# A change to a kernel

A Trainium2 kernel in Tile. Each change is traced through the code before it is run; then its result is given, and at the end why.

## The inputs

From the reference program:

~~~python
D_MODEL = 1024
BATCH = 1
SEQ = 2048
DEPTH = 1
DEC_BATCH = 1
DEC_SEQ = 64
PAST_LEN = 1024
CHUNK = 64
D_POOL = D_MODEL // 2
N_POOL_GROUPS = 4
POOL_GROUP = D_POOL // N_POOL_GROUPS
POOL_WINDOWS = (2, 4, 8, 16)
POOL_BUF = max(POOL_WINDOWS) - 1
D_LSTM = D_MODEL - D_POOL
N_HEADS = 4
HEAD_DIM = D_LSTM // N_HEADS
D_MIX = D_POOL + D_LSTM
D_IN = D_POOL + 4 * D_LSTM + 2 * N_HEADS
D_FF = 2816
CONV_W = 3
CONV_BUF = CONV_W - 1
EPS = 1e-6
kernel_name = 'hymba_pool_mlstm_convffn_stream'
_drawn_inputs = setup_inputs
def setup_inputs(seed: int = 0) -> dict:
    key = jax.random.key(seed)
    ks = jax.random.split(key, 32)
    f32 = jnp.float32
    nrm = lambda k, s, sc: jax.random.normal(k, s, f32) * sc
    b_i = nrm(ks[0], (DEPTH, N_HEADS), 0.1)
    b_f = jnp.linspace(3.0, 6.0, N_HEADS, dtype=f32)[None, :] + nrm(ks[1], (DEPTH, N_HEADS), 0.1)
    return {
        'x_prompt': nrm(ks[2], (BATCH, SEQ, D_MODEL), 1.0),
        'x_sample': nrm(ks[3], (DEC_BATCH, DEC_SEQ, D_MODEL), 1.0),
        'state_pool': nrm(ks[4], (DEPTH, DEC_BATCH, POOL_BUF, D_POOL), 1.0),
        'state_mlstm_C': nrm(ks[5], (DEPTH, DEC_BATCH, N_HEADS, HEAD_DIM, HEAD_DIM), 0.1),
        'state_mlstm_n': nrm(ks[6], (DEPTH, DEC_BATCH, N_HEADS, HEAD_DIM), 0.1),
        'state_mlstm_m': jax.random.uniform(ks[7], (DEPTH, DEC_BATCH, N_HEADS), f32, 0.0, 1.0),
        'state_conv': nrm(ks[8], (DEPTH, DEC_BATCH, CONV_BUF, 2 * D_FF), 1.0),
        'c_prompt': nrm(ks[9], (BATCH, D_MODEL), 1.0),
        'c_sample': nrm(ks[10], (DEC_BATCH, D_MODEL), 1.0),
        'w_ada': nrm(ks[11], (DEPTH, D_MODEL, 6 * D_MODEL), 0.5 * D_MODEL ** -0.5),
        'b_ada': nrm(ks[12], (DEPTH, 6 * D_MODEL), 0.01),
        'g_norm1': 1.0 + nrm(ks[13], (DEPTH, D_MODEL), 0.05),
        'w_in': nrm(ks[14], (DEPTH, D_MODEL, D_IN), D_MODEL ** -0.5),
        'b_gate': jnp.concatenate([b_i, b_f], -1),
        'w_pool': nrm(ks[15], (DEPTH, N_POOL_GROUPS, POOL_GROUP, POOL_GROUP), POOL_GROUP ** -0.5),
        's_pool': 1.0 + nrm(ks[16], (DEPTH, D_POOL), 0.05),
        'g_head': 1.0 + nrm(ks[17], (DEPTH, D_LSTM), 0.05),
        'w_out': nrm(ks[18], (DEPTH, D_MIX, D_MODEL), D_MIX ** -0.5),
        'g_norm2': 1.0 + nrm(ks[19], (DEPTH, D_MODEL), 0.05),
        'w_up': nrm(ks[20], (DEPTH, D_MODEL, 2 * D_FF), D_MODEL ** -0.5),
        'w_conv': nrm(ks[21], (DEPTH, CONV_W, 2 * D_FF), CONV_W ** -0.5),
        'b_conv': nrm(ks[22], (DEPTH, 2 * D_FF), 0.01),
        'w_down': nrm(ks[23], (DEPTH, D_FF, D_MODEL), D_FF ** -0.5),
        'g_final': 1.0 + nrm(ks[24], (D_MODEL,), 0.05),
    }
def setup_inputs(seed=0):
    import zlib
    import numpy as np
    out = dict(_drawn_inputs(seed))
    spreads = {}
    factors = {'state_pool': 3.271,
     'state_mlstm_m': 7.52,
     's_pool': 5.561,
     'g_head': 8.0,
     'b_conv': 34.177,
     'state_conv': 4.354}
    for name, (base, spread) in spreads.items():
        noise = np.random.default_rng([zlib.crc32(name.encode()), seed]).standard_normal(out[name].shape)
        drawn = base * np.exp(spread * noise) if base else spread * noise
        out[name] = __import__('jax').numpy.asarray(drawn.astype(out[name].dtype))
    for name, factor in factors.items():
        out[name] = (out[name] * factor).astype(out[name].dtype)
    return out
~~~

## The kernel

This version passes the check below. Parts that the changes do not touch are left out, as marked.

~~~python
from contextlib import ExitStack
import numpy as np
import concourse.bass as bass
import concourse.tile as tile
from concourse import mybir
from concourse._compat import with_exitstack
F32 = mybir.dt.float32
F32R = mybir.dt.float32r
AF = mybir.ActivationFunctionType
ALU = mybir.AluOpType
PSUM = bass.MemoryType.PSUM
DRAM = bass.MemoryType.DRAM
P = 128
D = 1024
KD = D // P
TP, TS = 2048, 64
NTOK = TP + TS
GT = 512
NG = TP // GT
TMAX = GT + TS
# ... lines 21 to 24 left out
NE = 3
# ... lines 26 to 30 left out
NH = 4
VC = (256, 264)
# ... lines 33 to 41 left out
BN = ("B11", "B21", "T2", "T3", "B22", "T1", "T4")
V_G1, V_G2, V_GF, V_SP, V_GH = 0, 8, 16, 24, 28
V_BC, V_WC, V_BA, V_CP, V_SC = 32, 76, 208, 256, 272
NV = 360
# ... lines 46 to 49 left out
def tile_layer(ctx: ExitStack, tc: tile.TileContext, xT, vecs, cst, rst, rowv, w_mod, w_ada, w_qkou, w_v, w_pool,
               w_out, w_up, w_down, st_C, st_pool, yT, o_pool, o_C, o_m, o_conv):
    nc = tc.nc
    act, dve, pool, pe = nc.scalar, nc.vector, nc.gpsimd, nc.tensor
    cp = ctx.enter_context(tc.tile_pool(name="cp", bufs=1))
    wp = ctx.enter_context(tc.tile_pool(name="wp", bufs=WB))
    pd = ctx.enter_context(tc.tile_pool(name="pd", bufs=1))
    large, small, third = [ctx.enter_context(tc.tile_pool(name=nm, bufs=b, space=PSUM))
                           for nm, b in (("pl", 4), ("ps", 2), ("pt", 2))]
    turn = {"mm": [large] * 4, "m2": [small, small, third, third]}
    def bank(nm, shape=(P, 512)):
        q = turn[nm]
        q.append(q.pop(0))
        return q[-1].tile(list(shape), F32, tag="bank", name=nm)
    dr = ctx.enter_context(tc.tile_pool(name="dr", bufs=1, space=DRAM))
    def mm_ps():
        return bank("mm")
    def m2_ps():
        return bank("m2")
    rctx, actx = ExitStack(), ExitStack()
    fctx = ctx.enter_context(ExitStack())
    sp = rctx.enter_context(tc.tile_pool(name="sp", bufs=5, side="right"))
    mx = rctx.enter_context(tc.tile_pool(name="mx", bufs=KD, side="right"))
    hp = actx.enter_context(tc.tile_pool(name="hp", bufs=KD))
# ... lines 74 to 80 stand in the diff
            try:
                next(q[0])
                return
# ... lines 84 to 90 stand in the diff
    UE = 16 + GT + 16 + TS
    def big(tile):
        return tile.bitcast(F32).rearrange("p a t -> p (a t)")
    def beside(pool_of, tag, k):
        t = pool_of.tile([P, 2 * TMAX], F32R, tag=tag, name=f"{tag}{k}")
        return t.rearrange("p (a t) -> p a t", a=2)
    def gap(pool_of, n):
        pool.memset(pool_of.tile([P, n], F32, tag=f"gap{n}", name=f"gap{n}", bufs=1), 0.0)
    gap(mx, SET)
# ... lines 100 to 102 left out
    V = cp.tile([P, NV], F32, tag="V", name="V")
    nc.sync.dma_start(out=V, in_=vecs)
# ... lines 105 to 121 left out
    GH = cp.tile([P, NH], F32, tag="GH", name="GH")
# ... lines 123 to 126 left out
    def raw_tile():
        return wp.tile([P, WN], F32, tag="raw", name="raw", bufs=RB)
# ... lines 129 to 134 left out
    def ada(m, first):
# ... lines 136 to 138 left out
        def load(i):
            if first:
                if i % 2 == 0 and i < len(todo):
                    w = a1.tile([P, 4, 256], F32, tag="w4", name="w4", bufs=5).rearrange("p (a b) c -> p a (b c)", a=2)
                    for d in range(2):
                        got[i + d] = w[:, d]
                        tc.keep_in_program_order(nc.sync.dma_start(out=w[:, d], in_=src[i + d]))
            elif i < len(todo):
                got[i] = raw_tile()[:, :512]
                nc.sync.dma_start(out=got[i], in_=src[i])
        lead = 4 if first else 3
        for i in range(lead):
            load(i)
        yield
        accs = []
        for i, (j, k) in enumerate(todo):
            if k == 0:
                acc = [a1.tile([P, 512], F32, tag="acc", name="acc", bufs=4) for _ in range(2)]
                accs += acc
            w = got.pop(i)
            for s in range(2):
                if k == 0:
                    dve.tensor_scalar(out=acc[s], in0=w, scalar1=CA[:, k, s:s + 1], scalar2=None, op0=ALU.mult)
                else:
                    dve.scalar_tensor_tensor(out=acc[s], in0=w, scalar=CA[:, k, s:s + 1], in1=acc[s],
                                             op0=ALU.mult, op1=ALU.add)
            load(i + lead)
            yield
        yield
        pt = m2_ps()
        for c, acc in enumerate(accs):
            pe.matmul(pt[32 * c:32 * c + 32, :], ones[:, 0:32], acc, start=True, stop=True)
        MR = scr()
# ... lines 172 to 174 left out
        pt = m2_ps()
        for n in range(4):
            pe.transpose(pt[:, n * P:(n + 1) * P], MR[:, n * P:(n + 1) * P], ident)
        for j in range(2):
            bia = V[:, V_BA + m * 8 + 4 * j:V_BA + m * 8 + 4 * j + 4]
# ... lines 180 to 185 left out
    def scale_cols(G, v0, m, k0, n):
        dve.scalar_tensor_tensor(out=G[:, k0:k0 + n], in0=MOD[:, m, k0:k0 + n], scalar=1.0,
                                 in1=V[:, v0 + k0:v0 + k0 + n].unsqueeze(2).broadcast_to([P, n, 2]),
                                 op0=ALU.add, op1=ALU.mult)
# ... lines 190 to 192 left out
    for g in range(NG):
# ... lines 194 to 197 left out
        o.blks = [(0, 256), (256, 576)] if o.last else [(0, GT)]
        o.segs = [(0, GT, 0)] + ([(GT, TMAX, 1)] if o.last else [])
        o.chunks = [(c * P, P, 0) for c in range(4)] + ([(GT, TS, 1)] if o.last else [])
        o.tsegs = [(0, 4, P, 0)] + ([(4, 5, TS, 1)] if o.last else [])
        o.pieces = []
        for bi, (lo, hi) in enumerate(o.blks):
            for (a, b, s) in o.segs:
                l, h = max(lo, a), min(hi, b)
                if l < h:
                    o.pieces.append((bi, l - lo, h - lo, l, h, s))
        groups.append(o)
# ... lines 209 to 214 stand in the diff
        out = []
        for c in (0, n // 2):
            w = n // 2
            new = (key, c) not in place_of
            kept = hl_kept[place_of.setdefault((key, c), len(place_of)), :, :, :w]
            out.append((src[:, c:c + w], w, OUT, kept) if new else (kept, w, WHOLE, None))
        return out
    for g in range(NG):
        rows = [[halves((hv, kh), w_v[hv][kh], 4 * VC[hv]) for kh in (0, 1)] for hv in (1, 0)]
        for kh in (0, 1):
            stream += [u for two in zip(rows[0][kh], rows[1][kh]) for u in two] if g == 0 else []
        stream += [u for hv in rows for kh in hv for u in kh] if g else []
        for hd in range(NH):
            for b in (4, 8, 12):
                stream += halves(b + hd, w_qkou[b + hd], 1024)
# ... lines 230 to 236 stand in the diff
    KEPT = (WS2, WS1)
    def down_order(nf):
        out = [(n, k) for n in range(NE - 1) for k in range(nf - 2)] + [(n, nf - 2) for n in range(NE - 1)]
        out += [(NE - 1, k) for k in range(nf - 1)] + [(n, nf - 1) for n in range(NE)]
        return out + [(n, k) for n in range(NE, KD) for k in range(nf)]
    def up_unit(f, i):
        return w_up[NF + f if i > 1 else f, :, (i % 2) * 512:(i % 2) * 512 + 512]
    wsplit = dr.tile([NF, len(KEPT), P, 2, 512], F32, tag="wsplit", name="wsplit")
    def sum_unit(g, f, i):
# ... lines 246 to 249 left out
    for g in range(NFG):
        for (f0, f1_) in PARTS:
            late = []
            for f in range(f0, f1_):
                stream += [(up_unit(f, 0), 512), (up_unit(f, 1), 512)] + late
                stream += [sum_unit(g, f, i) for i in (WS2, WS3, WS4, WS1)]
# ... lines 256 to 259 left out
            for i, (n, k) in enumerate(order):
                if i == f1_ - f0 - 2:
                    stream += late
                c = f0 + k // 4 * 4
                if k % 4 == 0 or (n, c) not in seen:
                    seen.add((n, c))
                    d = min(c + 4, f1_)
                    stream.append((w_down[n, :, c * P:d * P], (d - c) * P, OUT, None, ends and n >= NE))
# ... lines 268 to 270 left out
    class Unit:
        state = 0
        w = raw = None
        def home(self):
            if self.stays:
                return pair_of(spare[0].tile([P, XT], F32R, tag="hx", name="wt", bufs=2 * len(BN)), 512, 512)
            return wt_tile(self.n)
    def issue():
        u = Unit()
        src, u.n, place, u.keep, u.stays = stream[pos[0]] + (OUT, None, False)[len(stream[pos[0]]) - 2:]
        u.at = pos[0]
        if place == OUT:
            u.raw = raw_tile()
            nc.sync.dma_start(out=u.raw[:, :u.n], in_=src)
        else:
# ... lines 286 to 289 left out
            else:
                u.raw = u.w.bitcast(F32)[:, 1]
                nc.sync.dma_start(out=u.raw[:, :u.n], in_=src)
        pos[0] += 1
        pend.append(u)
    def work_out(u, upto=2):
        if u.state == 0 and upto > 0:
            if u.w is None:
                u.w = u.home()
            act.activation(u.w[:, 0, :u.n], u.raw[:, :u.n], AF.Copy)
            u.state = 1
        if u.state == 1 and upto > 1:
            dve.tensor_tensor(out=u.w[:, 1, :u.n], in0=u.raw[:, :u.n], in1=u.w[:, 0, :u.n].bitcast(F32), op=ALU.subtract)
# ... lines 303 to 306 left out
    def pump():
        while True:
            for i, u in enumerate(pend[:ahead[1]]):
                if u.w is not None or live[0] < ahead[2] or u.stays:
                    work_out(u, 2 if i < ahead[1] - ahead[3] else 1)
            if (pos[0] >= len(stream) or len(pend) >= ahead[0] or live[0] >= ahead[2]
# ... lines 313 to 316 left out
    def get_unit():
        if not pend:
            issue()
        u = pend.pop(0)
# ... lines 321 to 323 left out
    class Row:
        def __init__(self):
            self.units = []
        def at(self, i):
# ... lines 328 to 332 left out
    HIGHS = ((0, 0), (1, 0), (0, 1))
    quiet = []
    def gemm(ps, W, mv, o, ks=None, order=None, late=None, ups=(1, 3, 4, 6)):
        order = order or list(range(len(mv)))
        ks = ks or order
        for k in ks:
            if late is not None and k == late:
                drain(0, 2)
            at = order.index(k)
            U = W.at(at // 4)
            for pi, (a, b) in enumerate(PASSES):
                for bi, (lo, hi) in enumerate(o.blks):
                    pe.matmul(ps[bi][:, :hi - lo], U[:, a, k % 4 * P:(k % 4 + 1) * P], mv[k][:, b, lo:hi],
                              start=(at == 0 and pi == 0), stop=(k == order[-1] and pi == 2))
            if at in (1, 2, 4, 6, 7):
                tick(0)
            if at in ups and not quiet:
                tick(4)
            if at in (1, 3, 5) and o.last and not spare:
                tick(1)
            if at in ((2, 5) if o.g else (4,)) and not quiet and not spare:
# ... lines 354 to 359 stand in the diff
            if next(gen, 0) == 0:
                bg[2].remove(gen)
    def hl_tile(k):
        return beside(hp, "hl", k)
    def mx_tile(k):
        return beside(mx, "mx", k)
    def split(dst, src, w):
        act.activation(dst[:, 0, :w], src, AF.Copy)
        dve.tensor_tensor(out=dst[:, 1, :w], in0=src, in1=dst[:, 0, :w].bitcast(F32), op=ALU.subtract)
    def sq_acc(ssum, src, T, first):
        if first:
            act.activation(ssum[:, :T], src, AF.Square)
        else:
            s = scr()
            act.activation(s[:, :T], src, AF.Square)
            dve.tensor_tensor(out=ssum[:, :T], in0=ssum[:, :T], in1=s[:, :T], op=ALU.add)
    def ssum_tile():
        return sp.tile([P, TMAX], F32, tag="ssum", name="ssum", bufs=1)
    def rstd_cols(sums, o, out):
        ps = m2_ps()
        for ti, (lo, n, s) in enumerate(o.chunks):
            for i, t in enumerate(sums):
                pe.matmul(ps[:n, ti:ti + 1], t[:, lo:lo + n], ones[:, 0:1], start=(i == 0), stop=(i == len(sums) - 1))
        for (a, b, n, s) in o.tsegs:
            dve.tensor_scalar(out=out[:n, a:b], in0=ps[:n, a:b], scalar1=1.0 / D, scalar2=EPS,
                              op0=ALU.mult, op1=ALU.add)
            pool.tensor_tensor(out=out[:n, a:b], in0=out[:n, a:b], in1=half[:n, :b - a], op=ALU.pow)
    def col_sums(pt, src, o, first, last):
        for ti, (lo, n, s) in enumerate(o.chunks):
# ... lines 389 to 391 left out
    def rstd_rows(ssum, o, out, pt=None):
        R = scr() if pt is None else fscr()
        if pt is None:
            pt = m2_ps()
# ... lines 396 to 401 left out
        pt = m2_ps()
# ... lines 403 to 406 left out
        for (a, b, n, s) in o.tsegs:
            dve.tensor_scalar(out=out[:n, a:b], in0=pv[:n, a:b, 0], scalar1=1.0 / D, scalar2=EPS,
                              op0=ALU.mult, op1=ALU.add)
            pool.tensor_tensor(out=out[:n, a:b], in0=out[:n, a:b], in1=half[:n, :b - a], op=ALU.pow)
    def bcast(rs, o, box):
        rb = sp.tile([P, TMAX], F32, tag="rb", name="rb", bufs=1)
        dg = scr()
        dh = sp.tile([P, TMAX], F32R, tag="scr", name="dh")
        dl = sp.tile([P, TMAX], F32R, tag="scr", name="dl")
        for (a, b, n, s) in o.tsegs:
# ... lines 417 to 419 left out
            dve.tensor_tensor(out=v, in0=ident[:n, :n].unsqueeze(1).broadcast_to([n, b - a, n]),
                              in1=rs[:n, a:b].unsqueeze(2).broadcast_to([n, b - a, n]), op=ALU.mult)
            act.activation(dh[:n, lo:lo + w], dg[:n, lo:lo + w], AF.Copy)
            dve.tensor_tensor(out=dl[:n, lo:lo + w], in0=dg[:n, lo:lo + w], in1=dh[:n, lo:lo + w].bitcast(F32),
                              op=ALU.subtract)
        yield
        yield
        for (a, b, n, s) in o.tsegs:
            lo = a * P
            w = (b - a) * n
            ps = m2_ps()
            pe.matmul(ps[:, :w], ones_r[:n, :], dh[:n, lo:lo + w], start=True, stop=False)
            pe.matmul(ps[:, :w], ones_r[:n, :], dl[:n, lo:lo + w], start=False, stop=True)
            act.activation(rb[:, lo:lo + w], ps[:, :w], AF.Copy)
        box.append(rb)
        yield
    def modulate(dst, x, k, rb, G, sh, o):
        t = scr()
        for (a, b, s) in o.segs:
            dve.scalar_tensor_tensor(out=t[:, a:b], in0=x[:, a:b], scalar=G[:, k, s:s + 1], in1=rb[:, a:b],
                                     op0=ALU.mult, op1=ALU.mult)
            act.activation(dst[:, 0, a:b], t[:, a:b], AF.Identity, bias=sh(k, s))
            dve.scalar_tensor_tensor(out=dst[:, 1, a:b], in0=t[:, a:b], scalar=sh(k, s),
                                     in1=dst[:, 0, a:b].bitcast(F32), op0=ALU.add, op1=ALU.subtract)
    x2d = dr.tile([KD, P, NTOK], F32, tag="x2d", name="x2d")
    h2d = dr.tile([KD, P, FT], F32, tag="h2d", name="h2d")
    Bd = dr.tile([len(BN), 4, P, 2, FH], F32, tag="Bd", name="Bd")
# ... lines 447 to 450 left out
    def load_x(k, o):
        x = scr()
        nc.sync.dma_start(out=x[:, :o.T], in_=xT[k, :, o.t0:o.t0 + o.T])
        return x
    def norm_apply(o, box, h):
        xs = [big(hl_tile(k)) for k in range(KD)]
        for k, x in enumerate(xs):
            nc.sync.dma_start(out=x[:, :o.T], in_=xT[k, :, o.t0:o.t0 + o.T])
        yield
        for k, x in enumerate(xs):
# ... lines 461 to 474 left out
    def outproj(o, mix, between):
# ... lines 476 to 479 left out
        for rows in [(0, 1)] + [(n,) for n in range(2, KD)]:
            xs = nx
            Ws = [Row() for _ in rows]
            pss = [[mm_ps() for _ in o.blks] for _ in rows]
            if len(rows) == 1:
                gemm(pss[0], Ws[0], mix, o, order=order, ups=(4,))
            else:
                for W, ps in zip(Ws, pss):
                    gemm(ps, W, mix, o, ks=order[:6], order=order)
                quiet.clear()
                for W, ps in zip(Ws, pss):
                    gemm(ps, W, mix, o, ks=order[6:], order=order, late=1)
            while squares and squares[0][0] < rows[0] - (rows[0] < KD - 1):
                n, t = squares.pop(0)
                col_sums(pt, t, o, n == 0, False)
            nx = [load_x(rows[-1] + 1, o)] if rows[-1] + 1 < KD else []
            for n, x, ps in zip(rows, xs, pss):
                for (bi, pa, pb, a, b, s) in o.pieces:
                    dve.scalar_tensor_tensor(out=x[:, a:b], in0=ps[bi][:, pa:pb], scalar=gt1(n, s), in1=x[:, a:b],
                                             op0=ALU.mult, op1=ALU.add)
                nc.sync.dma_start(out=x2d[n, :, o.t0:o.t0 + o.T], in_=x[:, :o.T])
            if rows[0] == 0:
# ... lines 502 to 504 left out
            for n, x in zip(rows, xs):
                if o.last:
                    t = scr() if n < KD - 1 else fscr("ssum")
# ... lines 508 to 511 left out
        bg[0].append(stat2(o, ssum, squares, pt))
# ... lines 513 to 522 left out
    def fscr(dt=F32):
        if dt in ("rb", "rbn", "ssum"):
            return spare[0].tile([P, FT], F32, tag=dt, name=dt)
        return spare[0].tile([P, FT], dt, tag="fscr", name="fscr", bufs=6)
# ... lines 527 to 529 left out
    class Sums:
        def __init__(self):
            self.tiles = {}
        def make(self, nm, j):
            t = spare[0].tile([P, XT], F32R, tag="hx", name="hx", bufs=2 * len(BN))
            t = t.rearrange("p (r t) -> p r t", t=XR)
            if nm == NUDGED and j == 1:
                self.tiles[nm, j] = [t[:, 0:2, :FH], t[:, 2:3, :FH], t[:, 3:4, NUDGE:NUDGE + FH]]
            else:
                self.tiles[nm, j] = [t[:, 0:2, :FH], t[:, 2:4, :FH]]
            return self.tiles[nm, j]
        def load(self, nm):
            for j in range(2):
                t = self.make(nm, j)
                r = 0
                for v in t:
                    b, n = r % 2, v.shape[1]
                    nc.sync.dma_start(out=v.bitcast(F32), in_=Bd[BN.index(nm), 2 * j + r // 2, :, b:b + n])
                    r += n
        def at(self, nm, kc, part):
# ... lines 550 to 553 left out
    def bcast_cols(rs, t0, w, box, scr, r0=0):
# ... lines 555 to 576 left out
        for lo in range(0, w, FH):
# ... lines 578 to 590 left out
    def norm_h(o, rows, scr):
        todo = [(t0, k) for t0 in (o.t0, o.t0 + FH) for k in range(KD)]
        xs = []
        def load(i):
            t0, k = todo[i]
            xs.append(rows[i % 10])
            nc.sync.dma_start(out=xs[i], in_=x2d[k, :, t0:t0 + FH])
# ... lines 598 to 608 left out
    def sums_of(xs, scr, put):
# ... lines 610 to 614 left out
        def parts(*ops):
# ... lines 616 to 618 left out
            for nm, src in ops:
                hi, lo, end = put(nm)
# ... lines 621 to 663 left out
    def norm_sums(o, B, scr):
        xs = {}
        def load(kc):
            xs[kc] = [scr(), scr()]
            for x, k in zip(xs[kc], (kc, kc + 4)):
                nc.sync.dma_start(out=x[:, :FT], in_=h2d[k])
        load(1)
        yield
        for kc in range(1, 4):
            if kc < 3:
                load(kc + 1)
            for i, _ in enumerate(sums_of(xs.pop(kc), scr, lambda nm: (B.at(nm, kc, 0), B.at(nm, kc, 1), lambda: None))):
                if kc > 1 and i % 2 == 1 and kc * 4 + i // 2 - 8 < len(BN):
                    nm = BN[kc * 4 + i // 2 - 8]
# ... lines 678 to 700 left out
    if True:
        a1 = actx.enter_context(tc.tile_pool(name="a1", bufs=1))
        a2 = actx.enter_context(tc.tile_pool(name="a2", bufs=2))
        C = a1.tile([P, NCST - P], F32, tag="C", name="C")
        RST = a1.tile([4, TMAX], F32, tag="RST", name="RST")
        def up_sums():
            def load(f, c):
                w = a1.tile([P, 4, 256], F32, tag="w4", name="w4", bufs=5)
                for i in range(2):
                    tc.keep_in_program_order(nc.sync.dma_start(out=w[:, 2 * i:2 * i + 2, :], in_=w_up[NF * i + f].rearrange(
                        "p (h c) -> p h c", h=2)[:, :, c:c + 256]))
                return w
# ... lines 713 to 748 left out
        def norm1(o, xs, box):
            ssum = ssum_tile()
            def load(k):
                if o.g == 1 and k < KD:
                    tc.keep_in_program_order(nc.sync.dma_start(out=xs[k], in_=xT[k, :, o.t0:o.t0 + o.T]))
# ... lines 754 to 918 left out
        WPO = a1.tile([P, 2, 512], F32R, tag="WPO", name="WPO")
# ... lines 920 to 934 left out
        def small_inputs(*pairs):
            for out, src in pairs:
                tc.keep_in_program_order(nc.sync.dma_start(out=out, in_=src))
# ... lines 938 to 974 left out
        def gate_rows(o, gt, cols):
# ... lines 976 to 1011 left out
            dve.tensor_tensor(out=cc[:4, :T], in0=ir[:4, :T], in1=b_[:4, :T], op=ALU.subtract)
            act.activation(R4[0:4, :T], cc[:4, :T], AF.Copy)
            r = ir
            for (a, b, n, s) in o.tsegs:
                lo, w, m0 = a * P, (b - a) * n, mo[s]
                dve.tensor_tensor(out=r[:4, lo:lo + w], in0=b_[:4, lo:lo + w], in1=M[:, m0:m0 + w], op=ALU.subtract)
                act.activation(R4[64:68, lo:lo + w], M[:, m0:m0 + w], AF.Copy, scale=-2.0)
# ... lines 1019 to 1025 left out
            act.activation(RHL[0:4, :T], r[:4, :T], AF.Copy)
            dve.tensor_tensor(out=RHL[32:36, :T], in0=r[:4, :T], in1=RHL[0:4, :T].bitcast(F32), op=ALU.subtract)
# ... lines 1028 to 1031 left out
            for (a, b, n, s) in o.tsegs:
                pt = m2_ps()
# ... lines 1034 to 1043 left out
            pb = m2_ps()
# ... lines 1045 to 1050 left out
        def evac(o, ps, dst, fn, **kw):
            for bi, (lo, hi) in enumerate(o.blks):
                act.activation(dst[:, lo:hi], ps[bi][:, :hi - lo], fn, **kw)
        def proj(o, h, ups=(1, 3, 4, 6)):
            W = Row()
            ps = [mm_ps() for _ in o.blks]
            gemm(ps, W, h, o, ups=ups)
            return ps
        def proj_qko(o, h):
            q = a2.tile([P, TMAX], F32, tag="q", name="q")
            evac(o, proj(o, h), q, AF.Copy)
            k = a2.tile([P, TMAX], F32, tag="k", name="k")
            evac(o, proj(o, h), k, AF.Copy, scale=HD ** -0.5)
            th = a2.tile([P, TMAX], F32, tag="th", name="th", bufs=1)
            evac(o, proj(o, h, (1, 3, 4, 6, 7)), th, AF.Tanh, scale=0.5)
            return q, k, th
        def lstm(o, hd, qko, va, cols, mix):
# ... lines 1068 to 1070 left out
            at = a2.tile([P, TMAX], F32, tag="at", name="at")
            kw = a2.tile([P, 5, P], F32, tag="kw", name="kw", bufs=1)
            nd = a2.tile([P, 5, 129], F32, tag="nd", name="nd")
            for (a, b, n, s) in o.tsegs:
                lo, w = a * P, (b - a) * n
                pr = m2_ps()
                pe.matmul(pr[:n, :w], E_r[:, hd:hd + 1].broadcast_to([P, n]), RHL[:, lo:lo + w], start=True, stop=True)
                for ti in range(a, b):
                    c0 = (ti - a) * n
                    act.activation(at[:n, ti * P:ti * P + n], pr[:n, c0:c0 + n], AF.Exp, bias=CL[:n, ti, 0, hd:hd + 1])
                v = at[:n, lo:lo + w].rearrange("p (t c) -> p t c", c=n)
# ... lines 1082 to 1084 left out
            for (a, b, n, s) in o.tsegs:
                lo, w = a * P, (b - a) * n
                pk = m2_ps()
                for ti in range(a, b):
                    pe.transpose(pk[:n, (ti - a) * P:(ti - a + 1) * P], k[:, ti * P:ti * P + n], ident)
                dve.tensor_tensor(out=kw[:n, a:b, :], in0=pk[:n, :(b - a) * P].rearrange("p (t c) -> p t c", c=P),
                                  in1=CL[:n, a:b, 3, hd:hd + 1].broadcast_to([n, b - a, P]), op=ALU.mult)
            if o.last:
                yield
            for (a, b, n, s) in o.tsegs:
                lo, w = a * P, (b - a) * n
                pq = m2_ps()
# ... lines 1097 to 1100 left out
                dve.tensor_tensor(out=at[:n, lo:lo + w], in0=at[:n, lo:lo + w], in1=pq[:n, :w], op=ALU.mult)
# ... lines 1102 to 1104 left out
            for (a, b) in ((0, 3), (3, len(o.chunks))):
# ... lines 1106 to 1109 left out
                for ti in range(a, b):
                    out = nx.get(ti)
                    if out is None:
                        out = st[ti + 1] = sm.tile([P, 129], F32, tag=f"st{ti}", name=f"st{ti}", bufs=1)
                    dve.scalar_tensor_tensor(out=out, in0=st[ti], scalar=GL[:, ti * 4 + hd:ti * 4 + hd + 1],
                                             in1=pv[:, ti - a, :], op0=ALU.mult, op1=ALU.add)
            yield
            sq = sm.tile([P, 5], F32, tag="sq", name="sq")
            for ti, (lo, n, s) in enumerate(o.chunks):
                pc = bank("m2", (P, 3, 129))
                pe.matmul(pc[:n, 1, :], q[:, lo:lo + n], st[ti], start=True, stop=True)
                pe.matmul(pc[:n, 0, :], at[:n, lo:lo + n], va[:n, ti, hd, :], start=True, stop=True)
                act.activation(nd[:n, ti, :], pc[:n, 0, :], AF.Copy)
                dve.scalar_tensor_tensor(out=nd[:n, ti, :], in0=pc[:n, 1, :], scalar=CL[:n, ti, 1, hd:hd + 1],
                                         in1=nd[:n, ti, :], op0=ALU.mult, op1=ALU.add)
                jk = sm.tile([P, P], F32, tag="jk", name="jk", bufs=1)
                act.activation(jk[:n, :], nd[:n, ti, 0:128], AF.Square, scale=HD ** -0.5,
# ... lines 1127 to 1130 left out
            for (a, b, n, s) in o.tsegs:
                den = nd[:n, a:b, 128]
                dve.tensor_tensor(out=sf[:n, a:b], in0=den, in1=den, op=ALU.mult)
                dve.tensor_tensor(out=sf[:n, a:b], in0=sf[:n, a:b], in1=CL[:n, a:b, 2, hd], op=ALU.max)
                dve.scalar_tensor_tensor(out=sf[:n, a:b], in0=sf[:n, a:b], scalar=EPS, in1=sq[:n, a:b],
                                         op0=ALU.mult, op1=ALU.add)
                pool.tensor_tensor(out=sf[:n, a:b], in0=sf[:n, a:b], in1=half[:n, :b - a], op=ALU.pow)
                hs = nd[:n, a:b, 0:128]
                dve.tensor_tensor(out=hs, in0=hs, in1=sf[:n, a:b].unsqueeze(2).broadcast_to([n, b - a, P]),
                                  op=ALU.mult)
# ... lines 1141 to 1143 left out
            hp = scr()
            for (a, b, n, s) in o.tsegs:
                lo, w = a * P, (b - a) * n
                ph = m2_ps()
# ... lines 1148 to 1150 left out
                act.activation(hp[:, lo:lo + w], ph[:, :w], AF.Copy, scale=GH[:, hd:hd + 1])
            dve.scalar_tensor_tensor(out=hp[:, :T], in0=th[:, :T], scalar=1.0, in1=hp[:, :T],
                                     op0=ALU.add, op1=ALU.mult)
            split(mix, hp[:, :T], T)
            yield
        def poolmix(o, gi, ps, mix):
            w = 2 << gi
            u = a1.tile([P, UE], F32, tag="u", name="u")
            s1 = a1.tile([P, UE], F32, tag="s1", name="s1")
            s2 = a1.tile([P, UE], F32, tag="s2", name="s2")
            E = UE if o.last else 16 + GT
            pool.tensor_copy(u[:, 0:16], UH[:, 0, gi, :])
            uo = (16, GT + 32)
            for (bi, pa, pb, a, b, s) in o.pieces:
                d0 = uo[s] + a - (GT if s else 0)
                act.activation(u[:, d0:d0 + b - a], ps[bi][:, pa:pb], AF.Copy)
            if o.last:
                pool.tensor_copy(u[:, 16 + GT:32 + GT], UH[:, 1, gi, :])
                pool.tensor_copy(PO[:, 0, gi, :], u[:, GT + 1:GT + 16])
                pool.tensor_copy(PO[:, 1, gi, :], u[:, UE - 15:UE])
            else:
                pool.tensor_copy(UH[:, 0, gi, :], u[:, GT:GT + 16])
            cur, sh, st = u, 1, 1
            bufs = [s1, s2]
            for i in range(gi + 1):
                nx = bufs[i % 2]
# ... lines 1177 to 1181 left out
            df = scr()
            for (a, b, s) in o.segs:
                d0 = uo[s]
                n = b - a
                if o.g == 0:
                    dve.tensor_tensor(out=df[:, 0:16], in0=cur[:, 16:32],
                                      in1=C[:, C_CNT + 16 * gi:C_CNT + 16 * gi + 16], op=ALU.mult)
                    dve.tensor_tensor(out=df[:, 0:16], in0=df[:, 0:16], in1=u[:, 16:32], op=ALU.subtract)
                    a, d0, n = 16, 32, n - 16
                dve.scalar_tensor_tensor(out=df[:, a:b], in0=cur[:, d0:d0 + n], scalar=1.0 / w, in1=u[:, d0:d0 + n],
# ... lines 1192 to 1207 stand in the diff
            drain(1, 2, 3, 4)
            nc.sync.dma_start(out=o_pool, in_=PO)
            nc.sync.dma_start(out=o_C[:, 0], in_=SP[0])
            nc.sync.dma_start(out=o_C[:, 1], in_=SN)
            nc.sync.dma_start(out=o_m[0], in_=M[:, GT:GT + 1])
            nc.sync.dma_start(out=o_m[1], in_=M[:, TMAX + 1:TMAX + 2])
            actx.close()
            spare.append(fctx.enter_context(tc.tile_pool(name="f1", bufs=1)))
            B.append(Sums())
            bg[1].append(norm_sums(fgroups[0], B[0], fscr))
        for o in groups:
            drain(1)
            if o.g == 1:
                bg[4].append(up_sums())
            if o.g > 0:
                bg[3].append(ada(2 + o.g, False))
                tick(3)
            if o.g == 0:
                with tc.manual_schedule(engines={ET.PE, ET.Activation, ET.DVE, ET.Pool}):
                    ps_v = first()
                    small_inputs((RST, rst), (C, cst[:, P:NCST]), (mask, cst[:, NCST:NCST + P]))
# ... lines 1229 to 1233 left out
            if o.g == 0:
                dve.tensor_copy(M[:, GT + 1:GT + 2], RV[:, 2:3])
                dve.tensor_scalar(out=GH, in0=V[:, V_GH:V_GH + NH], scalar1=0.5, scalar2=None, op0=ALU.mult)
                t = scr()
# ... lines 1238 to 1241 left out
            else:
                xs = rows_of(groups[o.g + 1])
            mix = [None] * NH + [mx_tile(NH + hd) for hd in range(NH)]
            box, hn = [], []
            for hd in range(NH):
                qko = proj_qko(o, h)
                if hd == 0:
                    drain(0)
                if hd == 0 and o.g == 0:
# ... lines 1251 to 1259 stand in the diff
                        bg[1].append(norm_h(fgroups[0], xs, lambda dt: sp.tile([P, TMAX], dt, tag="scr", name="scr")))
                    else:
# ... lines 1262 to 1267 stand in the diff
                ps = proj(o, h)
# ... lines 1269 to 1275 stand in the diff
            else:
                bg[1].append(norm_apply(groups[o.g + 1], box, hn))
                outproj(o, mix, nothing)
            h = hn
        drain(1, 2, 3, 4)
        rctx.close()
    f1 = spare[0]
    f2 = fctx.enter_context(tc.tile_pool(name="f2", bufs=1, side="right"))
    turn.update(mm=[third] * 2 + [large] * 4, m2=[small] * 2)
# ... lines 1285 to 1292 left out
    def do(n=1):
        for _ in range(n):
            if todo:
                todo.pop(0)()
    def both_of(a, b):
        return lambda: (a(), b())
    def ext_tile(o, f, tag):
        ext = f1.tile([P, EX], F32, tag="e" + tag, name="e" + tag, bufs=EB)
        pool.tensor_copy(ext[:, 0:2], UC[:, f, :])
        if o.last:
            pool.tensor_copy(ext[:, PT + 2:PT + 4], V[:, V_SC + 2 * f:V_SC + 2 * f + 2])
        return ext
    def wc(j, f):
        return V[:, V_WC + 44 * j + f:V_WC + 44 * j + f + 1]
    def conv_scale(o, f, ext, tag):
# ... lines 1308 to 1314 left out
        act.activation(t[:, :E], ext[:, 2:2 + E], AF.Identity, scale=wc(2, f), bias=V[:, V_BC + f:V_BC + f + 1])
        return t
    def conv_tap(o, f, ext, t, j):
        E = EX - 2 if o.last else FT
        dve.scalar_tensor_tensor(out=t[:, :E], in0=ext[:, j:j + E], scalar=wc(j, f), in1=t[:, :E],
                                 op0=ALU.mult, op1=ALU.add)
    def spans(o, half):
        return [(pa, pb, a + 2 + 2 * s) for (i, pa, pb, a, b, s) in o.pieces if i == half]
    def product(ps, Bo, nm, first):
        pump()
        U = get_unit()
        for kc in range(4):
            for pi, (a, b) in enumerate(PASSES):
                pe.matmul(ps[:, :FH], U[:, a, kc * P:(kc + 1) * P], Bo.at(nm, kc, b),
                          start=(first and kc == 0 and pi == 0), stop=(kc == 3 and pi == 2), skip_group_check=not first)
            if kc % 2:
                tick(0)
# ... lines 1332 to 1335 left out
    def half_tile(nm):
        return f1.tile([P, FH], F32, tag=nm, name=nm)
    class Pair:
        def __init__(self, o, Bo, f, i, av):
            self.o, self.Bo, self.f, self.i, self.av = o, Bo, f, i, av
        def products(self, old):
# ... lines 1342 to 1352 left out
            self.s1 = half_tile("s1")
            act.activation(self.s1, b1[:, :FH], AF.Copy)
# ... lines 1355 to 1362 left out
            act.activation(self.u2, b1[:, :FH], AF.Copy)
            rest((old, Pair.scale_g))
            self.ea = ext_tile(o, f, "a")
            for (a, b, d) in spans(o, 0):
                dve.tensor_tensor(out=self.ea[:, d:d + b - a], in0=b2[:, a:b], in1=self.s1[:, a:b], op=ALU.add)
# ... lines 1368 to 1370 left out
            tick(1)
# ... lines 1372 to 1374 left out
        def copy_u4(self):
            self.u4 = half_tile("u4")
            act.activation(self.u4, self.b1[:, :FH], AF.Copy)
# ... lines 1378 to 1399 left out
        def gate(self):
            E = EX - 2 if self.o.last else FT
            dve.tensor_tensor(out=self.tg[:, :E], in0=self.ta[:, :E], in1=self.tg[:, :E], op=ALU.mult)
        def split_hi(self):
            t = f2.tile([P, XT], F32R, tag="av", name="av", bufs=6)
            self.apart = not (self.o.last and self.f >= PARTS[-1][0])
            if self.apart:
# ... lines 1407 to 1411 left out
                self.av[self.i] = lambda b, lo, hi: d[:, b, lo // FH, w * b * (lo // FH):w * b * (lo // FH) + hi - lo]
            else:
                d = pair_of(t, 2 * XR, FT)
                self.cuts = [(lambda b, lo=a, hi=e: d[:, b, lo:hi], a + 2 * s, e + 2 * s) for (a, e, s) in self.o.segs]
                self.av[self.i] = lambda b, lo, hi: d[:, b, lo:hi]
            for cut, a, b in self.cuts:
                act.activation(cut(0), self.of_tg(cut(0), a, b), AF.Copy)
# ... lines 1419 to 1421 left out
        def split_lo(self):
            for cut, a, b in self.cuts:
                dve.tensor_tensor(out=cut(1), in0=self.of_tg(cut(0), a, b), in1=cut(0).bitcast(F32), op=ALU.subtract)
    def reload(Bo):
        for nm in BN:
            Bo.load(nm)
            yield
            yield
    def load_x2(o, ks=range(KD)):
        x3 = []
        for k in ks:
            x = f2.tile([P, FT], F32, tag=f"x{k}", name=f"x{k}")
            got = nc.sync.dma_start(out=x, in_=x2d[k, :, o.t0:o.t0 + FT])
            if o.g > 0:
                tc.keep_in_program_order(got)
            x3.append(x)
        return x3
    def stat_cols(ps, out, tiles):
        nf = sum(1 for t in tiles if t == P)
        for (a, b, n) in ((0, nf, P), (nf, len(tiles), tiles[-1])):
            if a < b:
                dve.tensor_scalar(out=out[:n, a:b], in0=ps[:n, a:b], scalar1=1.0 / D, scalar2=EPS,
                                  op0=ALU.mult, op1=ALU.add)
                pool.tensor_tensor(out=out[:n, a:b], in0=out[:n, a:b], in1=half[:n, :b - a], op=ALU.pow)
    def final(o, x3, ssum):
        for _ in range(4):
            yield
        ps = m2_ps()
        tiles = [(t, min(P, FT - t)) for t in range(0, FT, P)]
        for ti, (t, n) in enumerate(tiles):
# ... lines 1452 to 1459 left out
        for k in range(KD):
            for a, b in ((0, FH), (FH, FT)):
                dve.scalar_tensor_tensor(out=x3[k][:, a:b], in0=x3[k][:, a:b], scalar=V[:, V_GF + k:V_GF + k + 1],
                                         in1=box[0][:, a:b], op0=ALU.mult, op1=ALU.mult)
# ... lines 1464 to 1467 left out
    def final_end(o, x3, sums, lo, hi):
        w = hi - lo
        tiles = [(t, min(P, hi - t)) for t in range(lo, hi, P)]
        for _ in range(4 if lo == 0 else 0):
            yield
        ps = m2_ps()
        rs = f1.tile([P, 5], F32, tag="rs", name="rs", bufs=2)
        for i, (sq, base) in enumerate(sums):
            for ti, (t, n) in enumerate(tiles):
# ... lines 1477 to 1481 left out
        pb = m2_ps()
        for ti, (t, n) in enumerate(tiles):
# ... lines 1484 to 1486 left out
        act.activation(rb[:, :w], pb[:, :w], AF.Copy)
        YG = ((0, 1), (1, 3), (3, 5), (5, 6), (6, 8))
        y = {}
        for (a, b) in YG:
            if a % 2 == 0 or b - a == 2:
                t = f1.tile([P, XT], F32R, tag="hx", name="y", bufs=2 * len(BN)).bitcast(F32)[:, :3 * w].rearrange(
# ... lines 1493 to 1497 left out
        def store(a, b):
            (nc.sync if a < 5 else nc.scalar).dma_start(
                out=yT[a:b, :, o.t0 + lo:o.t0 + hi].rearrange("k p t -> p k t"), in_=y[a][0][:, y[a][1]:y[a][1] + b - a, :w])
        if lo > 0:
            for k in (5, 6, 7):
                pool.tensor_tensor(out=y[k][0][:, y[k][1], :w], in0=x3[k][:, lo:hi], in1=rb[:, :w], op=ALU.mult)
        for (a, b) in YG:
            for k in range(a, b):
                if k < 5 or lo == 0:
                    dve.tensor_tensor(out=y[k][0][:, y[k][1], :w], in0=x3[k][:, lo:hi], in1=pb[:, :w], op=ALU.mult)
# ... lines 1508 to 1511 left out
    def fsq_acc(ssum, src, lo, hi, first):
        if first:
            act.activation(ssum[:, lo:hi], src, AF.Square)
        else:
            s = fscr()
            act.activation(s[:, lo:hi], src, AF.Square)
            pool.tensor_tensor(out=ssum[:, lo:hi], in0=ssum[:, lo:hi], in1=s[:, lo:hi], op=ALU.add)
# ... lines 1519 to 1521 left out
    for o in fgroups:
        Bo = B[o.g]
        for pi, (f0, f1_) in enumerate(PARTS):
            nf = f1_ - f0
            lastp = pi == len(PARTS) - 1
# ... lines 1527 to 1529 left out
            for f in range(f0, f1_):
                old, pair = pair, Pair(o, Bo, f, f - f0, av)
                if pi == 0 and not o.last and f == (1 if o.g else 0):
                    bg[1].append(prepare(fgroups[o.g + 1], next_scr if o.g else fscr))
                pair.products(old)
                if o.g == 0 and len(x3) < KD or pi == 0 and not bg[0]:
                    x3 += load_x2(o, range(len(x3), min(len(x3) + (3 if o.g else 2), KD)))
            if pi == 0:
                drain(0)
            if pi == 0 and o.g > 0:
                x3 += load_x2(o, range(len(x3), KD))
            if not o.last:
                if lastp:
                    drain(0, 1)
                    B.append(Sums())
                    bg[1].append(reload(B[-1]))
            if lastp:
                ssum = fscr("ssum")
            def down(ps, W, ks, secs, stays=False):
                for k in ks:
                    U = W.at(k // 4)
                    for (a, b) in PASSES:
                        for i, (lo, hi) in enumerate(secs):
                            pe.matmul(ps[i][:, :hi - lo], U[:, a, k % 4 * P:(k % 4 + 1) * P], av[k](b, lo, hi),
# ... lines 1554 to 1559 left out
                    else:
                        tick(1 - k % 2)
            def down_end(n, ps, secs):
                for i, (lo, hi) in enumerate(secs):
                    for (a, b, s) in o.segs:
                        a, b = max(a, lo), min(b, hi)
                        if a < b:
                            dve.scalar_tensor_tensor(out=x3[n][:, a:b], in0=ps[i][:, a - lo:b - lo], scalar=gt2(n, s),
                                                     in1=x3[n][:, a:b], op0=ALU.mult, op1=ALU.add)
                if not lastp:
                    return
                lo, hi = secs[0][0], secs[-1][1]
                if ends and n == KD - 1:
                    sq7 = fscr()
                    act.activation(sq7[:, :hi - lo], x3[n][:, lo:hi], AF.Square)
                    sums.append((sq7, lo))
                else:
                    fsq_acc(ssum, x3[n][:, lo:hi], lo, hi, n == 0)
                if ends:
                    act.activation(x3[n][:, lo:hi], x3[n][:, lo:hi], AF.Copy, scale=V[:, V_GF + n:V_GF + n + 1])
# ... lines 1580 to 1601 left out
            rows = {n: Row() for n in range(NE, KD)}
            for secs in [(c,) for c in ENDS] if ends else (both,):
                sums = [(ssum, 0)]
                for n in range(NE, KD):
                    ps = [mm_ps() for _ in secs]
                    down(ps, rows[n], range(nf), secs, ends)
                    down_end(n, ps, secs)
                if ends:
                    bg[0].append(final_end(o, x3, sums, *secs[0]))
        if not o.last:
            drain(1)
            bg[0].append(final(o, x3, ssum))
            x3 = []
    drain()
    nc.sync.dma_start(out=o_conv, in_=OC)
def _constants():
# ... lines 1618 to 1627 left out
    for h in range(NH):
# ... lines 1629 to 1631 left out
def kernel(**inputs):
# ... lines 1633 to 1643 left out
    sc = i["state_conv"][0, 0].reshape(2, 44, P).transpose(2, 1, 0).reshape(P, 88)
    arrays = {
        "xT": np.concatenate([i["x_prompt"][0], i["x_sample"][0]], 0).T.reshape(KD, P, NTOK),
        "vecs": np.concatenate([
            col(i["g_norm1"][0]), col(i["g_norm2"][0]), col(i["g_final"]), col(i["s_pool"][0]), col(i["g_head"][0]),
            col(i["b_conv"][0]), col(i["w_conv"][0]), col(i["b_ada"][0]), col(i["c_prompt"][0]),
            col(i["c_sample"][0]), sc], 1),
        "cst": _constants(),
        "rst": np.tile((np.arange(TMAX) % P != 0).astype(np.float32), (4, 1)),
        "rowv": np.stack([i["b_gate"][0, :4], i["b_gate"][0, 4:], i["state_mlstm_m"][0, 0]], 1),
        "w_mod": i["w_ada"][0][:, :2048].reshape(KD, P, 2, 4, 256)[:, :, ::-1].transpose(3, 0, 1, 2, 4).reshape(
            4, KD, P, 512),
        "w_ada": i["w_ada"][0][:, 2048:].reshape(KD, P, 4, 1024).transpose(2, 0, 1, 3),
# ... lines 1657 to 1663 stand in the diff
        "st_C": np.concatenate([i["state_mlstm_C"][0, 0].transpose(2, 0, 1),
                                i["state_mlstm_n"][0, 0].T[:, :, None]], 2),
        "st_pool": np.pad(i["state_pool"][0, 0].T.reshape(4, P, 15).transpose(1, 0, 2), ((0, 0), (0, 0), (1, 0))),
    }
    arrays = {k: np.ascontiguousarray(v) for k, v in arrays.items()}
    outs = {"yT": (KD, P, NTOK), "o_pool": (P, 2, 4, 15), "o_C": (P, 2, NH, 129), "o_m": (2, NH, 1),
            "o_conv": (P, 2, 2 * NF, 2)}
    nc = _bacc.Bacc("TRN2", target_bir_lowering=False, num_devices=1, dynamic_dma_scratch_size=1024)
    a = {k: nc.dram_tensor(k, v.shape, mybir.dt.from_np(v.dtype), kind="ExternalInput").ap() for k, v in arrays.items()}
    w_v = (a.pop("w_v0"), a.pop("w_v1"))
# ... lines 1674 to 1678 left out
    res = [np.ascontiguousarray(y[:TP])[None], np.ascontiguousarray(y[TP:])[None]]
    for s in range(2):
        Cn = r["o_C"][:, s]
        res += [
# ... lines 1683 to 1688 left out
    return tuple(res)
~~~

## The check

Each version is built for the chip and then run in the instruction-level simulator with its race detector on. The run must end, and the outputs must be finite and agree with the reference within bounds. A version can fail by a data race, a semaphore race, a deadlock, NaN or inf, wrong values, a read of memory that it has not written, or a refusal by the build. The simulator fills memory that was never written with NaN and refuses most reads of bytes that still belong to an earlier tile. Tile gives a tile its slot at its first write; tiles of one tag take their slots in the order in which the code first writes them, while other ready work may be reordered; a deadlock over slots is found when the kernel is built.

## Change 1, to the kernel above

~~~diff
--- before.py
+++ after.py
@@ -74,7 +74,7 @@
     sm = actx.enter_context(tc.tile_pool(name="sm", bufs=2))
     def scr():
         return sp.tile([P, TMAX], F32, tag="scr", name="scr")
-    bg = ([], [], [], [], [])
+    bg = ([], [], [], [], [], [])
     def tick(i=0):
         q = bg[i]
         while q:
@@ -84,7 +84,7 @@
             except StopIteration:
                 q.pop(0)
     def drain(*which):
-        for i in which or (0, 1, 2, 3, 4):
+        for i in which or (0, 1, 2, 3, 4, 5):
             while bg[i]:
                 tick(i)
     live = [0]
@@ -209,6 +209,7 @@
     U_ORDER = (3, 2, 1, 0)
     OUT, INSIDE, WHOLE = range(3)
     stream = []
+    w_fold = dr.tile([KD, P, 512], F32, tag="w_fold", name="w_fold")
     hl_kept = dr.tile([40, P, 2, WN], F32, tag="hl_kept", name="hl_kept")
     place_of = {}
     def halves(key, src, n):
@@ -230,7 +231,7 @@
         for gi in U_ORDER:
             stream += halves(gi, w_qkou[gi], 1024)
         for n in range(KD):
-            stream += [(w_out[n][:, c:c + 512], 512) for c in (512, 0)]
+            stream += [(w_out[n][:, 512:], 512), (w_fold[n], 512)]
     n_att = len(stream)
     wsum = dr.tile([NF, P, 4, 512], F32, tag="wsum", name="wsum")
     WS2, WS4, WS3, WS1 = range(4)
@@ -354,6 +355,8 @@
                 tick(3)
             if spare and at in (1, 3, 4, 6):
                 tick(1)
+            if at in (2, 4, 6):
+                tick(5)
         for i in (1, 3):
             tick(i)
         for gen in list(bg[2]):
@@ -1192,16 +1195,43 @@
                                          op0=ALU.mult, op1=ALU.subtract)
             split(mix, df[:, :o.T], o.T)
             yield
-            sc = V[:, V_SP + gi:V_SP + gi + 1]
-            for (lo, hi) in o.blks:
-                pp = m2_ps()
-                for (pi, (wi, di)) in enumerate(((0, 0), (1, 0), (0, 1))):
-                    pe.matmul(pp[:, :hi - lo], WPO[:, wi, gi * P:(gi + 1) * P], mix[:, di, lo:hi],
-                              start=(pi == 0), stop=(pi == 2))
-                act.activation(mix[:, 0, lo:hi], pp[:, :hi - lo], AF.Copy, scale=sc)
-                dve.scalar_tensor_tensor(out=mix[:, 1, lo:hi], in0=pp[:, :hi - lo], scalar=sc,
-                                         in1=mix[:, 0, lo:hi].bitcast(F32), op0=ALU.mult, op1=ALU.subtract)
-            yield
+        def fold():
+            t = scr()
+            small_inputs((t[:, :512], w_pool.rearrange("p g c -> p (g c)")))
+            rows = {}
+            def load(gi):
+                rows[gi] = a1.tile([P, 4, 256], F32, tag="w4", name="w4", bufs=5).rearrange("p a b -> p (a b)")
+                small_inputs((rows[gi].rearrange("p (n c) -> p n c", c=P),
+                              w_out[:, :, gi * P:(gi + 1) * P].rearrange("n p c -> p n c")))
+            load(0)
+            yield
+            for gi in range(NH):
+                c = slice(gi * P, (gi + 1) * P)
+                sc = V[:, V_SP + gi:V_SP + gi + 1]
+                act.activation(WPO[:, 0, c], t[:, c], AF.Copy, scale=sc)
+                dve.scalar_tensor_tensor(out=WPO[:, 1, c], in0=t[:, c], scalar=sc, in1=WPO[:, 0, c].bitcast(F32),
+                                         op0=ALU.mult, op1=ALU.subtract)
+            yield
+            for gi in range(NH):
+                raw, parts = rows.pop(gi), []
+                if gi + 1 < NH:
+                    load(gi + 1)
+                for h in range(2):
+                    w = a1.tile([P, 2, 512], F32R, tag="w4", name="w4", bufs=5)
+                    parts.append(w)
+                    split(w, raw[:, h * 512:(h + 1) * 512], 512)
+                    yield
+                for h, w in enumerate(parts):
+                    pp = m2_ps()
+                    for pi, (a, b) in enumerate(HIGHS):
+                        pe.matmul(pp, WPO[:, a, gi * P:(gi + 1) * P], w[:, b, :], start=(pi == 0), stop=(pi == 2))
+                    nm = ("s1", "s2")[h]
+                    res = a1.tile([P, UE], F32, tag=nm, name=nm)[:, :512]
+                    act.activation(res, pp, AF.Copy)
+                    tc.keep_in_program_order(nc.sync.dma_start(
+                        out=w_fold[4 * h:4 * h + 4, :, gi * P:(gi + 1) * P].rearrange("n p c -> p n c"),
+                        in_=res.rearrange("p (n c) -> p n c", c=P)))
+                yield
         def nothing():
             pass
         def leave():
@@ -1251,9 +1281,7 @@
                     bg[3].append(ada(2, True))
                 if hd == 2 and o.g == 0:
                     small_inputs((SS, st_C), (UH[:, 1], st_pool))
-                    t = scr()
-                    small_inputs((t[:, :512], w_pool.rearrange("p g c -> p (g c)")))
-                    split(WPO, t[:, :512], 512)
+                    bg[5].append(fold())
                 bg[0].append(lstm(o, hd, qko, va, cols, mix[4 + hd]))
                 if hd == 0:
                     if o.last:
@@ -1262,6 +1290,7 @@
                         bg[1].append(norm1(groups[o.g + 1], xs, box))
             if o.g > 0:
                 drain(3)
+            drain(5)
             quiet.append(1)
             mix[:NH] = [mx_tile(gi) for gi in range(NH)]
             for gi in U_ORDER:
@@ -1269,7 +1298,7 @@
                 pg = poolmix(o, gi, ps, mix[gi])
                 next(pg)
                 bg[2].append(pg)
-            drain(1, 3)
+            drain(1, 3, 5)
             if o.last:
                 bg[1].append(early_sums())
                 outproj(o, mix, leave)
@@ -1657,7 +1686,7 @@
         "w_qkou": blocks(np.concatenate([w_in[:, :1536], w_in[:, 2048:2560]], 1), KD),
         "w_v0": v_cols[0].reshape(2, 4, P, 256).transpose(0, 2, 1, 3).reshape(2, P, 1024),
         "w_v1": v_cols[1].reshape(2, 4, P, 264).transpose(0, 2, 1, 3).reshape(2, P, 1056),
-        "w_pool": i["w_pool"][0].transpose(1, 0, 2),
+        "w_pool": i["w_pool"][0].transpose(2, 0, 1),
         "w_out": blocks(i["w_out"][0], KD),
         "w_up": blocks(i["w_up"][0], KD),
         "w_down": blocks(i["w_down"][0], NF),
~~~

### Trace

1. Hunks in order.
 - `bg` gains a sixth list, and the default of `drain` gains index 5.
 - `w_fold` is a DRAM tile [8, 128, 512].
 - The w_out half `c = 0` in `stream` becomes `(w_fold[n], 512)`.
 - `gemm` calls `tick(5)` at 2, 4, 6.
 - `poolmix` loses its WPO matmuls and one yield.
 - `fold()` is new. It uses tags scr, w4, s1, s2, the tile WPO, m2 banks and DMAs.
 - At `hd == 2`, g 0, `bg[5].append(fold())` replaces the load and split of WPO.
 - `drain(5)` follows the head loop; `drain(1, 3, 5)` follows the U loop.
 - The host array w_pool becomes `transpose(2, 0, 1)`.

2. Is the algebra kept? The old path computed sum over in of W[in,out]·x[in], then s[out], then w_out[out,d]. The new weight must be F[in,d] = sum over out of W[in,out]·s[out]·w_out[out,d]. A matmul is lhsT.T @ rhs, so lhsT needs out on partitions and in on columns. `transpose(2, 0, 1)` of [g,in,out] gives [out,g,in], which is that layout. `sc` is a [P,1] column indexed by out, now the partition. It was a column by out in the old code too, because the old output had out on partitions. The scale lands on the right axis.

3. Are the indices of w_out right? The kernel takes row block k of output block n as `w_out[n][:, k*128:(k+1)*128]`, since gemm uses `U[:, a, k % 4 * P:...]`. Load gi takes `w_out[:, :, gi*P:(gi+1)*P]` as p n c, so raw column n*128+c. Half h = 0 is n 0..3 and h = 1 is n 4..7. The store goes to `w_fold[4*h:4*h+4, :, gi*P:...]` from `res` as p (n c). For gi = 3, h = 1 that is w_fold[4..7, :, 384:512]. Over 4 gi and 2 h every element is written once. The stream still offers the head half first (`w_out[n][:, 512:]`), then the half for k 0..3, each 512 wide, so `W.at(at // 4)` finds the same unit as before.

4. Does mix hold what F expects? After `split(mix, df[:, :o.T], o.T)` it holds the hi and lo of the pooled difference, the old matmul's input. Nothing overwrites it now. The generator is shorter by one step. `next(gen, 0) == 0` removes it at exhaustion, and outproj's `late=1` still runs `drain(0, 2)` before k = 1. Fewer yields can only finish it earlier.

5. Precision. WPO hi/lo come from t·sc, and w_out's come from `split`. HIGHS gives (0,0), (1,0), (0,1), so only lo·lo is dropped, as in the old passes. `res` is fp32 and is split again by the unit path. No new coarse rounding appears.

6. Operand rules. ACT reads SBUF t with a [P,1] scale and writes F32R SBUF. DVE's scalar_tensor_tensor has both tensors in SBUF starting at partition 0, so the Trainium skill's different-quadrant hang does not apply. The matmul writes 512 fp32, exactly one bank, with start on the first pass and stop on the third. ACT evacuates `pp`; the DMA reads SBUF `res`, not PSUM. UE = 16+512+16+64 = 608, so `[:, :512]` fits. w4 as [P,4,256] F32 or [P,2,512] F32R is 4096 bytes per partition either way, so no slot grows.

7. When does fold run? It is appended after the q, k, o products of hd 2 in g 0. It has 2 + 4·3 = 14 yields. Head 3 runs three gemms with three `tick(5)` each, so 9 steps; `drain(5)` runs the rest before any U projection. The tags s1 and s2 are then free of poolmix, whose first use comes in the U loop. Each has one slot, so `res` of gi+1 waits for the store of gi, which is earlier in the code.

8. Can w4's five slots lock? At gi, raw gi and raw gi+1 are pinned until their splits. w0 is freed by a matmul that needs only WPO, w0 and a bank. `ada(2, True)` holds up to three pairs (i, i+2, i+4 with `lead = 4`). It was appended at hd 0 and gets tick(3) at `at` 4 and at each gemm's end, so about 12 steps in heads 1 and 2. One is the lead yield, leaving i = 0..10, and `load(14)` runs at i = 10: its last allocation precedes fold's first. With raw 0, raw 1 and w0, at most 6 tiles want 5 slots. The one that waits needs only DVE operations on an ada tile already loaded; those depend on no fold tile. Kept DMAs depend only on earlier instructions. No cycle is found.

9. scr: `t` is held from fold's first step to its second, a few gemm positions apart, one of five slots. Its readers need only its own DMA and V. A later scr that waits for t is not a source of those reads, so no cycle follows.

10. m2 banks: `pp` is written and read within one step, so it pins no bank over a yield. Tile orders each evacuation against the next matmul on that bank.

11. Is `w_fold[n]` read before it is written in code order? The reading DMA is traced in `issue()`, which runs ahead of consumption. After head 3's units are taken, the stream holds 4·2 = 8 U units, then w_out[0] high, then w_fold[0] as the tenth. The last stores are traced in `drain(5)`, which calls no pump. An early read would need ten units pending at that point. The bound is `len(pend) >= ahead[0]`, and the values of `ahead`, RB and WB are left out; nothing printed shows a lookahead of ten. With the read traced after the stores, the DRAM tile's tracked dependency makes it wait for their completion, which the Trainium skill requires, since a shared queue does not order two DMAs.

12. Later groups: fold is appended only under `o.g == 0`, so `drain(5)` and `tick(5)` find an empty list and `while q` falls through. w_fold is only read then. a1 closes in `leave`, long after.

13. Names: `small_inputs`, `split`, `HIGHS`, `WPO` are defined in the enclosing scope before fold runs; `h`, `w`, `c`, `t` are local to fold. The strided DMAs are three-dimensional with contiguous 128-element runs and partitions in dim 0 on the SBUF side.

14. Weighing. No certain fault was met. The riskiest access is the prefetched load of `w_fold[0]`; `drain(5)` before the U loop, with nine units ahead of it, closes it unless the unseen lookahead reaches ten, in which case unwritten DRAM would be read. Second is w4 pressure, closed in step 8. The forecast is that the version passes.

Verdict before the run: it passes the check (chance of passing: 79 in 100).

### Result

The version passed the check. It also gave the right result on a Trainium2 chip.

## Why change 1 passed

A near version produced NaN or inf:

~~~text
NonfiniteError: w_fold_128 has 32768 nan elements, 50%
~~~

From that version to this one:

~~~diff
--- before.py
+++ after.py
@@ -356,5 +356,5 @@
             if spare and at in (1, 3, 4, 6):
                 tick(1)
-            if at in (2, 6):
+            if at in (2, 4, 6):
                 tick(5)
         for i in (1, 3):
@@ -1291,4 +1291,5 @@
             if o.g > 0:
                 drain(3)
+            drain(5)
             quiet.append(1)
             mix[:NH] = [mx_tile(gi) for gi in range(NH)]
~~~

The place most easily broken is the order in which `w_fold` is stored and read. `issue()` traces the read of `(w_fold[n], 512)` ahead of its use, and a tracked dependency can only hold that load behind stores already traced. `drain(5)` before `quiet.append(1)` traces them all before the first U projection. The rule is in the code: the store must precede the prefetch in program order.

The near version lacks that line and ticks at `(2, 6)`. Fold stores block gi on its tick 5 + 3·gi, that is 5, 8, 11 and 14. Head 3's three gemms give six ticks, so only gi 0 is stored; the first U gemm brings eight, so gi 1 follows. `drain(1, 3, 5)` comes only after all four U gemms.

The message counts 32768 NaN as 50%, hence 65536 = 128·512 elements read: one `w_fold[n]`, with two of its four 128-column blocks unwritten. That fits a load, likely of `w_fold[0]`, issued after tick 8 and before tick 11, the third U gemm's first `tick(5)`.

In the passing version head 3 gives nine ticks and `drain(5)` runs the rest. Whether the added `4` alone would suffice: not run.

The trace in hindsight. Step 11 decided it: the load of `w_fold[0]`, tenth after head 3 (8 U halves, then the w_out high half), against `drain(5)`. Steps 7 and 11 recount correctly: 14 yields, nine ticks in head 3. 

Step 11 rested on the left-out values of `ahead`; the pass settles that the lookahead does not reach unwritten blocks, and the near run shows that such a read yields NaN, as step 14 feared. Step 8 rested on the left-out length of `todo`, and its six tiles against five slots left out w1, which is also wanted while w0 is held; the build's success settles that no slot deadlock arises.

To carry over. When a prefetched stream is pointed at DRAM that a stepped background generator fills, count the generator's ticks to each store and check that a drain completes them in program order before the prefetch can issue the first load.
